# A change to a kernel

A Trainium2 kernel in Tile. Each change is traced through the code before it is run; then its result is given, and at the end why.

## The inputs

From the reference program:

~~~python
D_MODEL = 1024
BATCH = 1
SEQ = 1024
DEPTH = 2
DEC_BATCH = 8
DEC_SEQ = 16
PAST_LEN = 128
CHUNK = 64
N_MIXERS = 2
N_A_LAYERS = (DEPTH + 1) // 2
N_B_LAYERS = DEPTH // 2
CONV_WIDTH = 4
EPS = 1e-6
D_RNN = D_MODEL
LRU_BLOCKS = 4
LRU_BLOCK_W = D_RNN // LRU_BLOCKS
LRU_C = 8.0
SSD_EXPAND = 2
D_INNER = SSD_EXPAND * D_MODEL
SSD_HEAD_DIM = 64
SSD_HEADS = D_INNER // SSD_HEAD_DIM
SSD_GROUPS = 4
SSD_HPG = SSD_HEADS // SSD_GROUPS
SSD_STATE = 128
SSD_GN = SSD_GROUPS * SSD_STATE
SSD_CONV_DIM = D_INNER + 2 * SSD_GN
SSD_IN_DIM = D_INNER + SSD_CONV_DIM + SSD_HEADS
D_FF = -(-8 * D_MODEL // (3 * 256)) * 256
kernel_name = 'hybrid_rglru_ssd_stream_step'
~~~

The reference program's inputs, by name, type and shape:

~~~text
x_prompt: float32 [1, 1024, 1024]
x_sample: float32 [8, 16, 1024]
state_lru_conv: float32 [1, 8, 3, 1024]
state_lru_h: float32 [1, 8, 1024]
state_ssd_conv: float32 [1, 8, 3, 3072]
state_ssd: float32 [1, 8, 32, 64, 128]
norm_mix_pre: float32 [2, 1024]
norm_mix_post: float32 [2, 1024]
norm_ffn_pre: float32 [2, 1024]
norm_ffn_post: float32 [2, 1024]
lru_w_in: float32 [1, 1024, 2048]
lru_conv_w: float32 [1, 4, 1024]
lru_conv_b: float32 [1, 1024]
lru_w_r: float32 [1, 4, 256, 256]
lru_b_r: float32 [1, 4, 256]
lru_w_i: float32 [1, 4, 256, 256]
lru_b_i: float32 [1, 4, 256]
lru_lambda: float32 [1, 1024]
lru_w_out: float32 [1, 1024, 1024]
ssd_w_in: float32 [1, 1024, 5152]
ssd_conv_w: float32 [1, 4, 3072]
ssd_conv_b: float32 [1, 3072]
ssd_dt_bias: float32 [1, 32]
ssd_a_log: float32 [1, 32]
ssd_d: float32 [1, 32]
ssd_norm: float32 [1, 2048]
ssd_w_out: float32 [1, 2048, 1024]
ffn_w_gate: float32 [2, 1024, 2816]
ffn_w_up: float32 [2, 1024, 2816]
ffn_w_down: float32 [2, 2816, 1024]
~~~

## The kernel

This version passes the check below. Parts that the changes do not touch are left out, as marked.

~~~python
from contextlib import ExitStack
import numpy as np
import concourse.bass as bass
import concourse.tile as tile
from concourse import bass_utils, mybir
from concourse._compat import with_exitstack
F32 = mybir.dt.float32
F32R = mybir.dt.float32r
AF = mybir.ActivationFunctionType
ALU = mybir.AluOpType
P = 128
D = 1024
KD = 8
SEQ, NS, LS = 1024, 8, 16
T = SEQ + NS * LS
TB, NTB = 384, 3
NQ = SEQ + NS * (LS + 3)
NPAD = NQ + 3
QC = NQ // 3
SQ0 = SEQ + 3
RW = 1180
DFF = 2816
NFF = DFF // P
NGF = NFF // 2
DIN = 2048
NG, HPG, HD, NST = 4, 8, 64, 128
NH = NG * HPG
NT = T // P
NC = SEQ // P
EPS = 1e-6
MUL, ADD, SUB, MIN, MAX = ALU.mult, ALU.add, ALU.subtract, ALU.min, ALU.max
def plan():
    u = [("rec", 0), ("rec", 1), ("rec", 2), ("rec", 3), ("gate", 0), ("rec", 4), ("rec", 5), ("gate", 1),
         ("rec", 6), ("gate", 2), ("rec", 7), ("gbr", 0), ("gbr", 1), ("gate", 3)]
    u += [("gbr", m) for m in range(2, 8)]
    u += [("lout", m) for m in range(8)]
    def ffn(l):
        r = []
        for b in range(NGF):
            r += [("fg", l, 2 * b), ("fu", l, 2 * b)]
            if 1 <= b < NGF - 1:
                r += [("fd", l, b - 1, 0), ("fd", l, b - 1, 1)]
            r += [("fg", l, 2 * b + 1), ("fu", l, 2 * b + 1)]
        return r + [("fd", l, b, h) for b in (NGF - 2, NGF - 1) for h in range(2)]
    u += ffn(0)
    u += [("dt",)]
    for g in range(NG):
        u += [("B", g), ("C", g)] + [("x", g, t) for t in range(4)]
    u += [("z", g, t) for g in range(NG) for t in range(4)]
    u += [("sout", s, m) for s in range(2) for m in range(KD)]
    u += ffn(1)
    return u
def lay_unit(d, w):
    def mt(a, c0):
        return a[:, c0:c0 + P].reshape(KD, P, P).transpose(1, 0, 2).reshape(P, 1024)
    k = d[0]
    if k == "rec":
        return mt(w["lru_w_in"][0], D + d[1] * P)
    if k == "gbr":
        return mt(w["lru_w_in"][0], d[1] * P)
    if k == "gate":
        r = w["lru_w_r"][0, d[1]].reshape(2, P, 256).transpose(1, 0, 2)
        i = w["lru_w_i"][0, d[1]].reshape(2, P, 256).transpose(1, 0, 2)
# ... lines 64 to 89 left out
PV = {}
# ... lines 91 to 95 left out
NPV = _o
CS = {}
# ... lines 98 to 101 left out
NCS = _o
def fm(v):
    n = v.shape[0] // P
    return v.reshape(n, P, *v.shape[1:]).swapaxes(0, 1).reshape(P, -1)
# ... lines 106 to 108 left out
    xt = np.ascontiguousarray(x.T).reshape(KD, P, T)
    wu = np.stack([lay_unit(d, w) for d in plan()])
    pv = np.zeros((P, NPV), np.float32)
    def put(n, a):
        pv[:, PV[n][0]:PV[n][1]] = a
# ... lines 114 to 137 left out
IN_SHAPES = dict(xt=(KD, P, T), wu=(len(plan()), P, 1024), pv=(P, NPV), cs=(P, NCS), scs=(24, P, 24),
                 s0=(NG, NS, P, 512))
OUT_SHAPES = dict(yt=(KD, P, T), lco=(P, KD, 27), lho=(P, KD, 9), sco=(24, P, 27), sp=(NG, P, 512),
                  ss=(NG, NS, P, 512))
def lay_outputs(r):
    y = r["yt"].reshape(D, T).T
    lco = r["lco"].transpose(1, 0, 2).reshape(D, 9, 3).transpose(1, 2, 0)
    lho = r["lho"].transpose(1, 0, 2).reshape(D, 9).T
    sco = r["sco"].reshape(3072, 9, 3).transpose(1, 2, 0)
    sp = r["sp"].transpose(0, 2, 1).reshape(1, 1, NH, HD, NST)
    ss = r["ss"].transpose(1, 0, 3, 2).reshape(1, NS, NH, HD, NST)
    c = np.ascontiguousarray
    return (c(y[:SEQ].reshape(1, SEQ, D)), c(y[SEQ:].reshape(NS, LS, D)),
            c(lco[None, :1]), c(lho[None, :1]), c(sco[None, :1]), c(sp),
            c(lco[None, 1:]), c(lho[None, 1:]), c(sco[None, 1:]), c(ss))
def seg(tb):
    return tb * TB, TB if tb < 2 else SEQ - 2 * TB
class Trunk:
    def __init__(self, ctx, tc, i, o):
        self.tc, self.nc, self.i, self.o = tc, tc.nc, i, o
        self.cp = ctx.enter_context(tc.tile_pool(name="cp", bufs=1))
        self.wp = ctx.enter_context(tc.tile_pool(name="wp", bufs=4))
        self.ap = ctx.enter_context(tc.tile_pool(name="ap", bufs=3))
        self.rp = ctx.enter_context(tc.tile_pool(name="rp", bufs=17))
        self.tp = ctx.enter_context(tc.tile_pool(name="tp", bufs=4))
        self.sm = ctx.enter_context(tc.tile_pool(name="sm", bufs=2))
        self.pm = ctx.enter_context(tc.tile_pool(name="pm", bufs=4, space=bass.MemoryType.PSUM))
        self.px = ctx.enter_context(tc.tile_pool(name="px", bufs=4, space=bass.MemoryType.PSUM))
        self.dr = ctx.enter_context(tc.tile_pool(name="dr", bufs=1, space=bass.MemoryType.DRAM))
        self.units = plan()
        self.n_raw = self.n_prep = self.n_take = 0
# ... lines 169 to 172 left out
    def nm(self, s):
        self.uid += 1
        return f"{s}_{self.uid}"
    def get(self, pool, tag, n, dt, s, bufs=None):
        t = pool.tile([P, n], dt, tag=tag, name=self.nm(s), bufs=bufs)
        self.allocs.setdefault(tag, []).append(t.tensor.name)
        return t
    def fifo(self):
# ... lines 181 to 189 left out
        for names in self.allocs.values():
            names = sorted(names, key=first.get)
            for a, b in zip(names, names[1:]):
                for w in writers[b]:
                    self.tc.add_manual_dep(w, writers[a][0].name, info, reason="slot order")
    def row(self, dt=F32, s="row"):
        return self.get(self.rp, "row", RW, dt, s)
    def tmp(self, n=TB, dt=F32, s="tmp"):
        return self.get(self.tp, "tmp", n, dt, s)
    def psm(self):
        return self.get(self.pm, "mm", 512, F32, "mm")
    def psx(self):
        return self.get(self.px, "aux", 512, F32, "aux")
    def pair(self, s):
        t = self.get(self.ap, "big", 2 * KD * TB, F32R, s)
        return t[:, :KD * TB], t[:, KD * TB:]
    def ahead(self, raw=2, prep=2):
        nc = self.nc
        while self.n_raw < min(len(self.units), self.n_take + raw):
            t = self.get(self.wp, "wr", 1024, F32, "wr", 2)
            nc.sync.dma_start(t, self.i["wu"][self.n_raw])
            self.raws[self.n_raw] = t
            self.n_raw += 1
        while self.n_prep < min(len(self.units), self.n_take + prep):
            r = self.raws.pop(self.n_prep)
            h, l = self.get(self.wp, "wh", 1024, F32R, "wh"), self.get(self.wp, "wl", 1024, F32R, "wl")
            nc.scalar.copy(h, r)
            nc.vector.tensor_tensor(out=l, in0=r, in1=h.bitcast(F32), op=SUB)
            self.preps[self.n_prep] = (h, l)
            self.n_prep += 1
    def take(self, *want):
        assert self.units[self.n_take] == want, (self.units[self.n_take], want)
        self.n_take += 1
        self.ahead(raw=2, prep=1)
        return self.preps.pop(self.n_take - 1)
    def mm3(self, ps, wh, wl, rh, rl, first, last):
        mm = self.nc.tensor.matmul
        mm(ps, wh, rh, start=first, stop=False)
        mm(ps, wh, rl, start=False, stop=False)
        mm(ps, wl, rh, start=False, stop=last)
    def gemm(self, w, act, n=TB):
        ps = self.psm()
        (wh, wl), (rh, rl) = w, act
        for k in range(KD):
            self.mm3(ps[:, :n], wh[:, k * P:(k + 1) * P], wl[:, k * P:(k + 1) * P],
                     rh[:, k * TB:(k + 1) * TB], rl[:, k * TB:(k + 1) * TB], k == 0, k == KD - 1)
        return ps
    def sumsq(self, srcs):
        nc = self.nc
        s = self.tmp(s="ss")
        nc.scalar.activation(s, srcs[0], AF.Square)
        for a in srcs[1:]:
            q = self.tmp(s="sq")
            nc.scalar.activation(q, a, AF.Square)
            nc.vector.tensor_tensor(out=s, in0=s, in1=q, op=ADD)
        return s
    def rstd_bc(self, s, n):
        nc = self.nc
        ps = self.psx()
        for c in range(3):
            nc.tensor.matmul(ps[:, c:c + 1], s[:, c * P:(c + 1) * P], self.ones[:, 0:1], start=True, stop=True)
        r = self.get(self.sm, "rs", 8, F32, "rs", 4)
        nc.scalar.activation(r[:, 0:3], ps[:, 0:3], AF.Sqrt, bias=self.eps, scale=1.0 / n)
        nc.vector.reciprocal(r[:, 4:7], r[:, 0:3])
        dg = self.tmp(s="dg")
        for c in range(3):
            nc.vector.tensor_scalar(out=dg[:, c * P:(c + 1) * P], in0=self.ident, scalar1=r[:, 4 + c:5 + c],
                                    scalar2=None, op0=MUL)
        pb = self.psx()
        nc.tensor.matmul(pb[:, :TB], self.ones, dg, start=True, stop=True)
        return pb
    def split(self, tb, rows):
        nc = self.nc
        h, l = self.pair("yhl")
        for k in range(KD):
            d = slice(k * TB, (k + 1) * TB)
            src = rows[k][:, tb * TB:(tb + 1) * TB]
            nc.scalar.copy(h[:, d], src)
            nc.vector.tensor_tensor(out=l[:, d], in0=src, in1=h[:, d].bitcast(F32), op=SUB)
        return h, l
    def pre_norm(self, tb, rows, gi):
        nc = self.nc
        c = slice(tb * TB, (tb + 1) * TB)
        s = self.sumsq([r[:, c] for r in rows])
        pb = self.rstd_bc(s, D)
        h, l = self.pair("hn")
        for k in range(KD):
            d = slice(k * TB, (k + 1) * TB)
            t = self.tmp(s="hn")
            nc.vector.scalar_tensor_tensor(out=t, in0=rows[k][:, c], scalar=self.pv("g", gi * 8 + k), in1=pb[:, :TB],
                                           op0=MUL, op1=MUL)
            nc.scalar.copy(h[:, d], t)
            nc.vector.tensor_tensor(out=l[:, d], in0=t, in1=h[:, d].bitcast(F32), op=SUB)
        return h, l
    def boundary(self, tb, rows, xin, gpost, gpre, xout):
        nc = self.nc
        c = slice(tb * TB, (tb + 1) * TB)
        s = self.sumsq([r[:, c] for r in rows])
        pb = self.rstd_bc(s, D)
        for k in range(KD):
            xk = self.get(self.tp, "xk", TB, F32, "xk", 2)
            nc.sync.dma_start(xk, xin[k][:, c])
            r = rows[k][:, c]
            nc.vector.scalar_tensor_tensor(out=r, in0=r, scalar=self.pv("g", gpost * 8 + k), in1=pb[:, :TB],
                                           op0=MUL, op1=MUL)
            nc.gpsimd.tensor_tensor(out=r, in0=r, in1=xk, op=ADD)
            nc.sync.dma_start(xout[k][:, c], r)
        return self.pre_norm(tb, rows, gpre) if gpre is not None else None
    def pv(self, n, j, w=1):
        a = PV[n][0] + j
        return self.pvt[:, a:a + w]
    def cst(self, n):
        return self.cs[:, CS[n][0]:CS[n][1]]
    def evac_pad(self, ps, row, tb):
        nc = self.nc
        c0, n = seg(tb)
        nc.scalar.copy(row[:, 3 + c0:3 + c0 + n], ps[:, :n])
        if tb == 2:
            v = row[:, SQ0:SQ0 + 152].rearrange("p (b s) -> p b s", s=19)
            nc.scalar.copy(v[:, :, 3:19], ps[:, n:TB].rearrange("p (b s) -> p b s", s=LS))
    def pad_row(self, state):
        nc = self.nc
        row = self.row(s="pad")
        v = row[:, SQ0:SQ0 + 152].rearrange("p (b s) -> p b s", s=19)
        nc.gpsimd.memset(row[:, 0:3], 0.0)
        nc.gpsimd.tensor_copy(v[:, :, 0:3], state.rearrange("p (b s) -> p b s", s=3))
        return row
    def conv(self, row, out, cw, cb, cso):
        nc = self.nc
        v = row[:, SQ0:SQ0 + 152].rearrange("p (b s) -> p b s", s=19)
        nc.gpsimd.tensor_copy(cso[:, 0:3], row[:, SEQ:SEQ + 3])
        nc.gpsimd.tensor_copy(cso[:, 3:27].rearrange("p (b s) -> p b s", s=3), v[:, :, 16:19])
        nc.scalar.activation(out[:, :NQ], row[:, :NQ], AF.Identity, bias=cb, scale=cw[:, 0:1])
        for k in range(1, 4):
            nc.vector.scalar_tensor_tensor(out=out[:, :NQ], in0=row[:, k:k + NQ], scalar=cw[:, k:k + 1],
                                           in1=out[:, :NQ], op0=MUL, op1=ADD)
    def softplus(self, out, x, t1, t2, t3):
        nc = self.nc
        V = nc.vector
        nc.scalar.activation(t1, x, AF.Abs)
        nc.scalar.activation(t1, t1, AF.Exp, scale=-1.0)
        V.tensor_scalar(out=t2, in0=t1, scalar1=2.0, scalar2=None, op0=ADD)
        V.reciprocal(t2, t2)
        V.tensor_tensor(out=t1, in0=t1, in1=t2, op=MUL)
        V.tensor_tensor(out=t2, in0=t1, in1=t1, op=MUL)
        V.tensor_scalar(out=t3, in0=t2, scalar1=1.0 / 17, scalar2=None, op0=MUL)
        for n in (15, 13, 11, 9, 7, 5, 3):
            V.scalar_tensor_tensor(out=t3, in0=t3, scalar=1.0 / n, in1=t2, op0=ADD, op1=MUL)
        V.scalar_tensor_tensor(out=t3, in0=t3, scalar=1.0, in1=t1, op0=ADD, op1=MUL)
        V.tensor_scalar(out=t1, in0=x, scalar1=0.0, scalar2=None, op0=MAX)
        V.scalar_tensor_tensor(out=out, in0=t3, scalar=2.0, in1=t1, op0=MUL, op1=ADD)
    def lru(self, hn):
        nc = self.nc
        V, A, G = nc.vector, nc.scalar, nc.gpsimd
        lt = self.cp.tile([P, 48], F32, tag="lt", name="lt")
        nlam, spos, sneg = lt[:, 0:8], lt[:, 8:16], lt[:, 16:24]
        V.tensor_scalar(out=nlam, in0=self.pv("lam", 0, 8), scalar1=-1.0, scalar2=None, op0=MUL)
        self.softplus(spos, nlam, lt[:, 24:32], lt[:, 32:40], lt[:, 40:48])
        V.tensor_scalar(out=spos, in0=spos, scalar1=8.0, scalar2=None, op0=MUL)
        V.tensor_scalar(out=sneg, in0=spos, scalar1=-1.0, scalar2=None, op0=MUL)
        lco = self.cp.tile([P, KD * 27], F32, tag="lco", name="lco")
        lho = self.cp.tile([P, KD * 9], F32, tag="lho", name="lho")
        recs, xcs, xch, xcl = {}, {}, {}, {}
        def rec_tb(w, m, tb):
            if m not in recs:
                recs[m] = self.pad_row(self.pv("lcs", m * 24, 24))
            ps = self.gemm(w, hn[tb])
            self.evac_pad(ps, recs[m], tb)
            if tb == 2:
                xcs[m] = self.row(s="xc")
                self.conv(recs.pop(m), xcs[m], self.pv("lcw", m * 4, 4), self.pv("lcb", m), lco[:, m * 27:m * 27 + 27])
                xch[m], xcl[m] = self.row(F32R, "xch"), self.row(F32R, "xcl")
                A.copy(xch[m][:, :NQ], xcs[m][:, :NQ])
                V.tensor_tensor(out=xcl[m][:, :NQ], in0=xcs[m][:, :NQ], in1=xch[m][:, :NQ].bitcast(F32), op=SUB)
        def gate(w, k):
            wh, wl = w
            for j in range(2):
                m = 2 * k + j
                rt, it, at = self.row(s="r"), self.row(s="i"), self.row(s="a")
                for dst, o, b in ((rt, 0, "lbr"), (it, 256, "lbi")):
                    for c in range(3):
                        ps = self.psm()
                        cc = slice(c * QC, (c + 1) * QC)
                        for q in range(2):
                            ws = slice(q * 512 + o + j * P, q * 512 + o + (j + 1) * P)
                            self.mm3(ps[:, :QC], wh[:, ws], wl[:, ws], xch[2 * k + q][:, cc], xcl[2 * k + q][:, cc],
                                     q == 0, q == 1)
                        A.activation(dst[:, cc], ps[:, :QC], AF.Sigmoid, bias=self.pv(b, m))
                n = slice(0, NQ)
                A.activation(at[:, n], rt[:, n], AF.Exp, scale=sneg[:, m:m + 1])
                A.activation(rt[:, n], rt[:, n], AF.Tanh, scale=spos[:, m:m + 1])
                x = xcs[m]
                V.tensor_tensor(out=x[:, n], in0=x[:, n], in1=it[:, n], op=MUL)
                A.activation(it[:, n], at[:, n], AF.Square)
                V.scalar_tensor_tensor(out=rt[:, n], in0=it[:, n], scalar=1.0, in1=rt[:, n], op0=ADD, op1=MUL)
                A.activation(rt[:, n], rt[:, n], AF.Sqrt)
                V.tensor_tensor(out=x[:, n], in0=x[:, n], in1=rt[:, n], op=MUL)
                pa = at[:, SQ0 - 1:SQ0 + 151].rearrange("p (b s) -> p b s", s=19)[:, :, 0]
                px = x[:, SQ0 - 1:SQ0 + 151].rearrange("p (b s) -> p b s", s=19)[:, :, 0]
                G.memset(pa, 0.0)
                G.tensor_copy(px, self.pv("lh", m * 8, 8))
                V.tensor_tensor_scan(out=x[:, n], data0=at[:, n], data1=x[:, n], initial=0.0, op0=MUL, op1=ADD)
                vx = x[:, SQ0:SQ0 + 152].rearrange("p (b s) -> p b s", s=19)
                G.tensor_copy(lho[:, m * 9:m * 9 + 1], x[:, SEQ - 1:SEQ])
                G.tensor_copy(lho[:, m * 9 + 1:m * 9 + 9], vx[:, :, 15])
        def gbr_tb(w, m, tb):
            ps = self.gemm(w, hn[tb])
            t = self.tmp(s="gelu")
            A.activation(t, ps[:, :TB], AF.Gelu_apprx_tanh)
            c0, n = seg(tb)
            x = xcs[m]
            V.tensor_tensor(out=x[:, c0:c0 + n], in0=x[:, c0:c0 + n], in1=t[:, :n], op=MUL)
            if tb == 2:
                vx = x[:, SQ0:SQ0 + 152].rearrange("p (b s) -> p b s", s=19)[:, :, 0:LS]
                V.tensor_tensor(out=vx, in0=vx, in1=t[:, n:TB].rearrange("p (b s) -> p b s", s=LS), op=MUL)
        ws = [self.take("rec", m) for m in range(4)]
        for tb in range(NTB):
            for m in range(4):
                rec_tb(ws[m], m, tb)
        gate(self.take("gate", 0), 0)
        for ms, k in (((4, 5), 1), ((6,), 2), ((7,), None)):
            for m in ms:
                w = self.take("rec", m)
                for tb in range(NTB):
                    rec_tb(w, m, tb)
            if k is not None:
                gate(self.take("gate", k), k)
        nc.sync.dma_start(self.o["lco"].rearrange("p a b -> p (a b)"), lco)
        for m in (0, 1):
            w = self.take("gbr", m)
            for tb in range(NTB):
                gbr_tb(w, m, tb)
        gate(self.take("gate", 3), 3)
        nc.sync.dma_start(self.o["lho"].rearrange("p a b -> p (a b)"), lho)
        for m in (2, 3, 4, 5):
            w = self.take("gbr", m)
            for tb in range(NTB):
                gbr_tb(w, m, tb)
        ws = {m: self.take("gbr", m) for m in (6, 7)}
        gh = {}
        for tb in range(NTB):
# ... lines 431 to 446 left out
        mix = []
        res = []
        for half in range(2):
            ws = [self.take("lout", m) for m in range(4 * half, 4 * half + 4)]
            mix += [self.row(s="mix") for _ in range(4)]
            for tb in range(NTB):
                for j in range(4):
                    ps = self.gemm(ws[j], gh[tb])
                    A.copy(mix[4 * half + j][:, tb * TB:(tb + 1) * TB], ps[:, :TB])
                if half:
                    res.append(self.boundary(tb, mix, self.i["xt"], 1, 2, self.xs[0]))
        return res
    def ffn(self, l, hn, xin, xout, gpre):
        nc = self.nc
        V, A = nc.vector, nc.scalar
        acc = [None] * KD
        act = {}
        def up_tb(wg, wu, f, tb):
            if f not in act:
                act[f] = (self.row(F32R, "ah"), self.row(F32R, "al"))
            pg, pu = self.gemm(wg, hn[tb]), self.gemm(wu, hn[tb])
            t = self.tmp(s="silu")
            A.activation(t, pg[:, :TB], AF.Silu)
            V.tensor_tensor(out=t, in0=t, in1=pu[:, :TB], op=MUL)
            c = slice(tb * TB, (tb + 1) * TB)
            ah, al = act[f]
            A.copy(ah[:, c], t)
            V.tensor_tensor(out=al[:, c], in0=t, in1=ah[:, c].bitcast(F32), op=SUB)
        def down_tb(w, b, h, tb):
            wh, wl = w
            c = slice(tb * TB, (tb + 1) * TB)
            for m in range(4):
                ps = self.psm()
                for q in range(2):
                    ws = slice(q * 512 + m * P, q * 512 + (m + 1) * P)
                    ah, al = act[2 * b + q]
                    self.mm3(ps[:, :TB], wh[:, ws], wl[:, ws], ah[:, c], al[:, c], q == 0, q == 1)
                d = 4 * h + m
                if b == 0:
                    if tb == 0:
                        acc[d] = self.row(s="acc")
                    A.copy(acc[d][:, c], ps[:, :TB])
                else:
                    V.tensor_tensor(out=acc[d][:, c], in0=acc[d][:, c], in1=ps[:, :TB], op=ADD)
        for b in range(NGF):
            if b == 0:
                ws = [(self.take("fg", l, f), self.take("fu", l, f)) for f in range(2)]
                for tb in range(NTB):
                    for f in range(2):
                        up_tb(*ws[f], f, tb)
                continue
            w = self.take("fg", l, 2 * b), self.take("fu", l, 2 * b)
            for tb in range(NTB):
                up_tb(*w, 2 * b, tb)
            if b < NGF - 1:
                for h in range(2):
                    w = self.take("fd", l, b - 1, h)
                    for tb in range(NTB):
                        down_tb(w, b - 1, h, tb)
            w = self.take("fg", l, 2 * b + 1), self.take("fu", l, 2 * b + 1)
            for tb in range(NTB):
                up_tb(*w, 2 * b + 1, tb)
        last = [(b, h) for b in (NGF - 2, NGF - 1) for h in range(2)]
        ws = [self.take("fd", l, b, h) for b, h in last]
        res = []
        for tb in range(NTB):
            for w, (b, h) in zip(ws, last):
                down_tb(w, b, h, tb)
            res.append(self.boundary(tb, acc, xin, l * 4 + 3, gpre, xout))
        return res
    def dt_prep(self, w, hn):
        nc = self.nc
        V, A, G = nc.vector, nc.scalar, nc.gpsimd
        raw = self.row(s="dtr")
        for tb in range(NTB):
            ps = self.gemm(w, hn[tb])
            A.copy(raw[:NH, tb * TB:(tb + 1) * TB], ps[:NH, :TB])
        pt = self.psx()
        for c in range(NT):
            nc.tensor.transpose(pt[:, c * NH:(c + 1) * NH], raw[:NH, c * P:(c + 1) * P], self.ident[:NH, :NH])
        n = NT * NH
        q = self.row(s="dtq")
        dt, acs, dec, bd = (q[:, j * n:(j + 1) * n] for j in range(4))
        bds = self.cp.tile([P, NS * NH], F32, tag="bds", name="bds")
        r1 = self.row(s="dt1")
        t1, t2, t3, xr = (r1[:, j * n:(j + 1) * n] for j in range(4))
        V.tensor_tensor(out=xr.rearrange("p (c h) -> p c h", h=NH), in0=pt[:, :n].rearrange("p (c h) -> p c h", h=NH),
                        in1=self.pv("dtb", 0, NH).unsqueeze(1).to_broadcast([P, NT, NH]), op=ADD)
        self.softplus(dt, xr, t1, t2, t3)
        a = t2[:, :NH]
        A.activation(a, self.pv("alog", 0, NH), AF.Exp)
        dA = xr
        V.scalar_tensor_tensor(out=dA.rearrange("p (c h) -> p c h", h=NH), in0=dt.rearrange("p (c h) -> p c h", h=NH),
                               scalar=-1.0, in1=a.unsqueeze(1).to_broadcast([P, NT, NH]), op0=MUL, op1=MUL)
        k = NC * NH
        pa = self.psx()
        nc.tensor.matmul(pa[:, :k], self.cst("U"), dA[:, :k], start=True, stop=True)
        nc.tensor.matmul(pa[:, k:n], self.cst("Ub"), dA[:, k:n], start=True, stop=True)
        A.copy(acs, pa[:, :n])
        pb = self.psx()
        nc.tensor.matmul(pb[:, :k], self.ones, dA[:, :k], start=True, stop=True)
        nc.tensor.matmul(pb[:, k:n], self.cst("bones"), dA[:, k:n], start=True, stop=True)
        V.tensor_tensor(out=dec, in0=pb[:, :n], in1=acs, op=SUB)
        A.activation(dec, dec, AF.Exp)
        A.activation(bd[:, :k], pb[:, :k], AF.Exp)
        dm = t3[:, :NS * NH]
        for b in range(NS):
            V.tensor_scalar(out=dm[:, b * NH:(b + 1) * NH], in0=dA[:, k:n], scalar1=self.cst("sm")[:, b:b + 1],
                            scalar2=None, op0=MUL)
        pc = self.psx()
        nc.tensor.matmul(pc[:, :NS * NH], self.ones, dm, start=True, stop=True)
        A.activation(bds[:, :NS * NH], pc[:, :NS * NH], AF.Exp)
        aT = self.row(s="aT")
        for c in range(NT):
            if c % 4 == 0:
                pd = self.psx()
            nc.tensor.matmul(pd[:NH, (c % 4) * P:(c % 4 + 1) * P], dA[:, c * NH:(c + 1) * NH],
                             self.cst("U" if c < NC else "Ub"), start=True, stop=True)
            if c % 4 == 3 or c == NT - 1:
                c0 = c // 4 * 4
                A.copy(aT[:NH, c0 * P:(c + 1) * P], pd[:NH, :(c + 1 - c0) * P])
        nc.sync.dma_start(self.acd, aT[:NH, :T])
        return dt, acs, dec, bd, bds
    def core(self, g, q5):
        nc = self.nc
        V, A, G, M = nc.vector, nc.scalar, nc.gpsimd, nc.tensor
        dt, acs, dec, bd, bds = q5
        srow = self.row(s="S")
        for c in range(NT):
# ... lines 576 to 638 left out
            if not smp:
                pst = self.psx()
                M.matmul(pst, btok, xw, start=True, stop=True)
                if c == 0:
                    S = srow[:, 0:512]
                    A.copy(S, pst)
                else:
# ... lines 646 to 649 left out
                    S = S2
# ... lines 651 to 655 left out
                    V.tensor_scalar(out=bm, in0=btok, scalar1=self.cst("sm")[:, b:b + 1], scalar2=None, op0=MUL)
# ... lines 657 to 664 left out
    def ssd(self, hn, xin, xout):
        nc = self.nc
        V, A, G = nc.vector, nc.scalar, nc.gpsimd
        recs = {}
        def conv_tb(w, g, a, tb):
            mt = a * 4 + g if a == 4 else (20 + g if a == 5 else g * 4 + a)
            if (g, a) not in recs:
                st = self.get(self.sm, "cst", 24, F32, "cst", 4)
                nc.sync.dma_start(st, self.i["scs"][mt])
                recs[g, a] = self.pad_row(st)
            ps = self.gemm(w, hn[tb])
            r = recs[g, a]
            self.evac_pad(ps, r, tb)
            if tb == 2:
                xc = self.row(s="xc")
                co = self.get(self.sm, "cso", 27, F32, "cso", 4)
                self.conv(r, xc, self.pv("scw", mt * 4, 4), self.pv("scb", mt), co)
                nc.sync.dma_start(self.o["sco"][mt], co)
                A.activation(r[:, :SEQ], xc[:, :SEQ], AF.Silu)
                vx = xc[:, SQ0:SQ0 + 152].rearrange("p (b s) -> p b s", s=19)[:, :, 0:LS]
                A.activation(r[:, SEQ:T].rearrange("p (b s) -> p b s", s=LS), vx, AF.Silu)
                slot = {4: 0, 5: 1}.get(a, a + 2)
                nc.sync.dma_start(self.xbc[g][:, slot, :], r[:, :T])
                recs.pop((g, a))
        names = lambda g: [(("B", g), 4), (("C", g), 5)] + [(("x", g, t), t) for t in range(4)]
        q5 = self.dt_prep(self.take("dt"), hn)
        todo = [chunk for g in range(NG) for chunk in [self.core(g, q5)] * NT]
        credit = 0
        def advance(n, g_ready):
            nonlocal credit
            credit = min(credit + n, 3)
            while credit >= 1 and self.core_done < g_ready * NT:
                next(todo[self.core_done], None)
                self.core_done += 1
                credit -= 1
        for g in range(NG):
            us = names(g)
            if g == 0:
                ws = [(self.take(*n), a) for n, a in us[:3]]
                for tb in range(NTB):
                    for w, a in ws:
                        conv_tb(w, g, a, tb)
                us = us[3:]
            for n, a in us:
                w = self.take(*n)
                for tb in range(NTB):
                    conv_tb(w, g, a, tb)
                advance(1.5, g)
        for g in range(NG):
            ss = self.row(s="ssq")
            ys = []
            for t in range(4):
                advance(1.5, NG)
                w = self.take("z", g, t)
                y = self.row(s="y")
                ys.append(y)
                nc.sync.dma_start(y[:, :T], self.ysc[g][:, t, :])
                for tb in range(NTB):
                    c = slice(tb * TB, (tb + 1) * TB)
                    ps = self.gemm(w, hn[tb])
                    z = self.tmp(s="z")
                    A.activation(z, ps[:, :TB], AF.Silu)
                    V.tensor_tensor(out=y[:, c], in0=y[:, c], in1=z, op=MUL)
                    if t == 0:
                        A.activation(ss[:, c], y[:, c], AF.Square)
                    else:
                        q = self.tmp(s="ysq")
                        A.activation(q, y[:, c], AF.Square)
                        V.tensor_tensor(out=ss[:, c], in0=ss[:, c], in1=q, op=ADD)
            for tb in range(NTB):
                c = slice(tb * TB, (tb + 1) * TB)
                pb = self.rstd_bc(ss[:, c], 512)
                for t in range(4):
                    V.scalar_tensor_tensor(out=ys[t][:, c], in0=ys[t][:, c], scalar=self.pv("sng", g * 4 + t),
                                           in1=pb[:, :TB], op0=MUL, op1=MUL)
            for t in range(4):
                nc.sync.dma_start(self.ysc2[g][:, t, :], ys[t][:, :T])
        acc, res = [], []
        for s in range(2):
            yr = []
            for t in range(KD):
                r = self.row(s="yr")
                nc.sync.dma_start(r[:, :T], self.ysc2[2 * s + t // 4][:, t % 4, :])
                yr.append(r)
            yh = [self.split(tb, yr) for tb in range(NTB)]
            for half in range(2):
                ms = range(4 * half, 4 * half + 4)
                ws = [self.take("sout", s, m) for m in ms]
                for tb in range(NTB):
                    c = slice(tb * TB, (tb + 1) * TB)
                    for w, m in zip(ws, ms):
                        ps = self.gemm(w, yh[tb])
                        if s == 0:
                            if tb == 0:
                                acc.append(self.row(s="acc"))
                            A.copy(acc[m][:, c], ps[:, :TB])
                        else:
                            V.tensor_tensor(out=acc[m][:, c], in0=acc[m][:, c], in1=ps[:, :TB], op=ADD)
                    if s and half:
                        res.append(self.boundary(tb, acc, xin, 5, 6, xout))
        return res
    def run(self):
        nc = self.nc
        self.pvt = self.cp.tile([P, NPV], F32, tag="pv", name="pvt")
        self.cs = self.cp.tile([P, NCS], F32, tag="cs", name="cs")
        self.eps = self.cp.tile([P, 1], F32, tag="eps", name="eps")
        self.ident, self.ones = self.cst("ident"), self.cst("ones")
        nc.gpsimd.memset(self.eps, EPS)
        self.xs = [[self.dr.tile([P, T], F32, tag=f"xs{j}{k}", name=f"xs{j}{k}") for k in range(KD)]
                   for j in range(3)]
        self.xbc = [self.dr.tile([P, 6, T], F32, tag=f"xbc{g}", name=f"xbc{g}") for g in range(NG)]
        self.ysc = [self.dr.tile([P, 4, T], F32, tag=f"ysc{g}", name=f"ysc{g}") for g in range(NG)]
        self.ysc2 = [self.dr.tile([P, 4, T], F32, tag=f"ysd{g}", name=f"ysd{g}") for g in range(NG)]
        self.acd = self.dr.tile([NH, T], F32, tag="acd", name="acd")
        nc.sync.dma_start(self.cs, self.i["cs"])
        nc.sync.dma_start(self.pvt, self.i["pv"])
        xr = [self.row(s="x") for _ in range(KD)]
        for tb in range(NTB):
            c = slice(tb * TB, (tb + 1) * TB)
            for k in range(KD):
                nc.sync.dma_start(xr[k][:, c], self.i["xt"][k][:, c])
            if tb == 0:
                self.ahead()
        hn = [self.pre_norm(tb, xr, 0) for tb in range(NTB)]
        hn = self.lru(hn)
        hn = self.ffn(0, hn, self.xs[0], self.xs[1], 4)
        hn = self.ssd(hn, self.xs[1], self.xs[2])
        self.ffn(1, hn, self.xs[2], self.o["yt"], None)
        assert self.n_take == len(self.units)
        self.fifo()
@with_exitstack
def trunk_kernel(ctx: ExitStack, tc: tile.TileContext, ins: dict, outs: dict):
    Trunk(ctx, tc, ins, outs).run()
def kernel(**inputs):
    import concourse.bacc as bacc
    nc = bacc.Bacc("TRN2", target_bir_lowering=False, num_devices=1)
    arrays = lay_inputs(inputs)
    ins = {n: nc.dram_tensor(f"in_{n}", a.shape, F32, kind="ExternalInput").ap() for n, a in arrays.items()}
    outs = {n: nc.dram_tensor(f"out_{n}", s, F32, kind="ExternalOutput").ap() for n, s in OUT_SHAPES.items()}
    with tile.TileContext(nc) as tc:
        trunk_kernel(tc, ins, outs)
    r = bass_utils.run_bass_kernel_spmd(nc, [{f"in_{n}": a for n, a in arrays.items()}], core_ids=[0])
    return lay_outputs({n: np.asarray(r.results[0][f"out_{n}"]) for n in OUT_SHAPES})
~~~

## The check

Each version is built for the chip and then run in the instruction-level simulator with its race detector on. The run must end, and the outputs must be finite and agree with the reference within bounds. A version can fail by a data race, a semaphore race, a deadlock, NaN or inf, wrong values, a read of memory that it has not written, or a refusal by the build. The simulator fills memory that was never written with NaN and refuses most reads of bytes that still belong to an earlier tile. Tile gives a tile its slot at its first write; tiles of one tag take their slots in the order in which the code first writes them, while other ready work may be reordered; a deadlock over slots is found when the kernel is built.

## Change 1, to the kernel above

~~~diff
--- before.py
+++ after.py
@@ -30,18 +30,18 @@
 EPS = 1e-6
 MUL, ADD, SUB, MIN, MAX = ALU.mult, ALU.add, ALU.subtract, ALU.min, ALU.max
 def plan():
-    u = [("rec", 0), ("rec", 1), ("rec", 2), ("rec", 3), ("gate", 0), ("rec", 4), ("rec", 5), ("gate", 1),
-         ("rec", 6), ("gate", 2), ("rec", 7), ("gbr", 0), ("gbr", 1), ("gate", 3)]
+    u = [("rec", 0), ("rec", 1), ("rec", 2), ("rec", 3), ("gate", 0), ("rec", 4), ("gate", 1),
+         ("rec", 5), ("rec", 6), ("gate", 2), ("rec", 7), ("gbr", 0), ("gbr", 1), ("gate", 3)]
     u += [("gbr", m) for m in range(2, 8)]
     u += [("lout", m) for m in range(8)]
     def ffn(l):
         r = []
         for b in range(NGF):
             r += [("fg", l, 2 * b), ("fu", l, 2 * b)]
-            if 1 <= b < NGF - 1:
+            if b:
                 r += [("fd", l, b - 1, 0), ("fd", l, b - 1, 1)]
             r += [("fg", l, 2 * b + 1), ("fu", l, 2 * b + 1)]
-        return r + [("fd", l, b, h) for b in (NGF - 2, NGF - 1) for h in range(2)]
+        return r + [("fd", l, NGF - 1, h) for h in range(2)]
     u += ffn(0)
     u += [("dt",)]
     for g in range(NG):
@@ -159,7 +159,7 @@
         self.wp = ctx.enter_context(tc.tile_pool(name="wp", bufs=4))
         self.ap = ctx.enter_context(tc.tile_pool(name="ap", bufs=3))
         self.rp = ctx.enter_context(tc.tile_pool(name="rp", bufs=17))
-        self.tp = ctx.enter_context(tc.tile_pool(name="tp", bufs=4))
+        self.tp = ctx.enter_context(tc.tile_pool(name="tp", bufs=6))
         self.sm = ctx.enter_context(tc.tile_pool(name="sm", bufs=2))
         self.pm = ctx.enter_context(tc.tile_pool(name="pm", bufs=4, space=bass.MemoryType.PSUM))
         self.px = ctx.enter_context(tc.tile_pool(name="px", bufs=4, space=bass.MemoryType.PSUM))
@@ -234,6 +234,20 @@
             self.mm3(ps[:, :n], wh[:, k * P:(k + 1) * P], wl[:, k * P:(k + 1) * P],
                      rh[:, k * TB:(k + 1) * TB], rl[:, k * TB:(k + 1) * TB], k == 0, k == KD - 1)
         return ps
+    def split(self, tb, srcs, scale=None):
+        nc = self.nc
+        h, l = self.pair("hl")
+        for k in range(KD):
+            d = slice(k * TB, (k + 1) * TB)
+            if scale is None:
+                nc.scalar.copy(h[:, d], srcs[k])
+                nc.vector.tensor_tensor(out=l[:, d], in0=srcs[k], in1=h[:, d].bitcast(F32), op=SUB)
+            else:
+                g = self.pv("g", scale * 8 + k)
+                nc.scalar.activation(h[:, d], srcs[k], AF.Copy, scale=g)
+                nc.vector.scalar_tensor_tensor(out=l[:, d], in0=srcs[k], scalar=g, in1=h[:, d].bitcast(F32),
+                                               op0=MUL, op1=SUB)
+        return h, l
     def sumsq(self, srcs):
         nc = self.nc
         s = self.tmp(s="ss")
@@ -241,60 +255,63 @@
         for a in srcs[1:]:
             q = self.tmp(s="sq")
             nc.scalar.activation(q, a, AF.Square)
-            nc.vector.tensor_tensor(out=s, in0=s, in1=q, op=ADD)
+            nc.gpsimd.tensor_tensor(out=s, in0=s, in1=q, op=ADD)
         return s
     def rstd_bc(self, s, n):
         nc = self.nc
+        V = nc.vector
         ps = self.psx()
         for c in range(3):
             nc.tensor.matmul(ps[:, c:c + 1], s[:, c * P:(c + 1) * P], self.ones[:, 0:1], start=True, stop=True)
-        r = self.get(self.sm, "rs", 8, F32, "rs", 4)
-        nc.scalar.activation(r[:, 0:3], ps[:, 0:3], AF.Sqrt, bias=self.eps, scale=1.0 / n)
-        nc.vector.reciprocal(r[:, 4:7], r[:, 0:3])
+        r = self.get(self.sm, "rs", 16, F32, "rs", 2)
+        v, q, y, t = (r[:, 4 * j:4 * j + 3] for j in range(4))
+        V.tensor_scalar(out=v, in0=ps[:, 0:3], scalar1=1.0 / n, scalar2=EPS, op0=MUL, op1=ADD)
+        nc.scalar.activation(q, v, AF.Sqrt)
+        V.reciprocal(y, q)
+        V.tensor_tensor(out=t, in0=y, in1=y, op=MUL)
+        V.tensor_tensor(out=t, in0=t, in1=v, op=MUL)
+        V.tensor_scalar(out=t, in0=t, scalar1=-0.5, scalar2=1.5, op0=MUL, op1=ADD)
+        V.tensor_tensor(out=y, in0=y, in1=t, op=MUL)
         dg = self.tmp(s="dg")
         for c in range(3):
-            nc.vector.tensor_scalar(out=dg[:, c * P:(c + 1) * P], in0=self.ident, scalar1=r[:, 4 + c:5 + c],
-                                    scalar2=None, op0=MUL)
+            V.tensor_scalar(out=dg[:, c * P:(c + 1) * P], in0=self.ident, scalar1=y[:, c:c + 1],
+                            scalar2=None, op0=MUL)
         pb = self.psx()
         nc.tensor.matmul(pb[:, :TB], self.ones, dg, start=True, stop=True)
         return pb
-    def split(self, tb, rows):
-        nc = self.nc
-        h, l = self.pair("yhl")
+    def load_x(self, tb, src):
+        ts = []
+        for k0 in range(0, KD, 3):
+            r = self.row(s="x")
+            for k in range(k0, min(k0 + 3, KD)):
+                t = r[:, (k - k0) * TB:(k - k0 + 1) * TB]
+                self.nc.sync.dma_start(t, src[k][:, tb * TB:(tb + 1) * TB])
+                ts.append(t)
+        return ts
+    def pre(self, tb, srcs, gi):
+        if tb == 0:
+            self.rs = self.row(s="rstd")
+        hl = self.split(tb, srcs, gi)
+        pb = self.rstd_bc(self.sumsq(srcs), D)
+        self.nc.scalar.copy(self.rs[:, tb * TB:(tb + 1) * TB], pb[:, :TB])
+        return hl
+    def boundary(self, tb, rows, xin, gpost, gpre, xout):
+        nc = self.nc
+        c = slice(tb * TB, (tb + 1) * TB)
+        xt = self.load_x(tb, xin)
+        pb = self.rstd_bc(self.sumsq([r[:, c] for r in rows]), D)
         for k in range(KD):
-            d = slice(k * TB, (k + 1) * TB)
-            src = rows[k][:, tb * TB:(tb + 1) * TB]
-            nc.scalar.copy(h[:, d], src)
-            nc.vector.tensor_tensor(out=l[:, d], in0=src, in1=h[:, d].bitcast(F32), op=SUB)
-        return h, l
-    def pre_norm(self, tb, rows, gi):
-        nc = self.nc
-        c = slice(tb * TB, (tb + 1) * TB)
-        s = self.sumsq([r[:, c] for r in rows])
-        pb = self.rstd_bc(s, D)
-        h, l = self.pair("hn")
-        for k in range(KD):
-            d = slice(k * TB, (k + 1) * TB)
-            t = self.tmp(s="hn")
-            nc.vector.scalar_tensor_tensor(out=t, in0=rows[k][:, c], scalar=self.pv("g", gi * 8 + k), in1=pb[:, :TB],
-                                           op0=MUL, op1=MUL)
-            nc.scalar.copy(h[:, d], t)
-            nc.vector.tensor_tensor(out=l[:, d], in0=t, in1=h[:, d].bitcast(F32), op=SUB)
-        return h, l
-    def boundary(self, tb, rows, xin, gpost, gpre, xout):
-        nc = self.nc
-        c = slice(tb * TB, (tb + 1) * TB)
-        s = self.sumsq([r[:, c] for r in rows])
-        pb = self.rstd_bc(s, D)
-        for k in range(KD):
-            xk = self.get(self.tp, "xk", TB, F32, "xk", 2)
-            nc.sync.dma_start(xk, xin[k][:, c])
             r = rows[k][:, c]
             nc.vector.scalar_tensor_tensor(out=r, in0=r, scalar=self.pv("g", gpost * 8 + k), in1=pb[:, :TB],
                                            op0=MUL, op1=MUL)
-            nc.gpsimd.tensor_tensor(out=r, in0=r, in1=xk, op=ADD)
-            nc.sync.dma_start(xout[k][:, c], r)
-        return self.pre_norm(tb, rows, gpre) if gpre is not None else None
+            nc.vector.tensor_tensor(out=xt[k], in0=xt[k], in1=r, op=ADD)
+            nc.sync.dma_start(xout[k][:, c], xt[k])
+        return self.pre(tb, xt, gpre) if gpre is not None else None
+    def scaled(self, out, ps, tb, lo=0, hi=TB):
+        i, r = ps[:, lo:hi], self.rs[:ps.shape[0], tb * TB + lo:tb * TB + hi]
+        if len(out.shape) == 3:
+            i, r = (a.rearrange("p (b s) -> p b s", s=LS) for a in (i, r))
+        self.nc.vector.tensor_tensor(out=out, in0=i, in1=r, op=MUL)
     def pv(self, n, j, w=1):
         a = PV[n][0] + j
         return self.pvt[:, a:a + w]
@@ -303,10 +320,10 @@
     def evac_pad(self, ps, row, tb):
         nc = self.nc
         c0, n = seg(tb)
-        nc.scalar.copy(row[:, 3 + c0:3 + c0 + n], ps[:, :n])
+        self.scaled(row[:, 3 + c0:3 + c0 + n], ps, tb, 0, n)
         if tb == 2:
             v = row[:, SQ0:SQ0 + 152].rearrange("p (b s) -> p b s", s=19)
-            nc.scalar.copy(v[:, :, 3:19], ps[:, n:TB].rearrange("p (b s) -> p b s", s=LS))
+            self.scaled(v[:, :, 3:19], ps, tb, n, TB)
     def pad_row(self, state):
         nc = self.nc
         row = self.row(s="pad")
@@ -395,7 +412,8 @@
         def gbr_tb(w, m, tb):
             ps = self.gemm(w, hn[tb])
             t = self.tmp(s="gelu")
-            A.activation(t, ps[:, :TB], AF.Gelu_apprx_tanh)
+            self.scaled(t, ps, tb)
+            A.activation(t, t, AF.Gelu_apprx_tanh)
             c0, n = seg(tb)
             x = xcs[m]
             V.tensor_tensor(out=x[:, c0:c0 + n], in0=x[:, c0:c0 + n], in1=t[:, :n], op=MUL)
@@ -407,7 +425,7 @@
             for m in range(4):
                 rec_tb(ws[m], m, tb)
         gate(self.take("gate", 0), 0)
-        for ms, k in (((4, 5), 1), ((6,), 2), ((7,), None)):
+        for ms, k in (((4,), 1), ((5, 6), 2), ((7,), None)):
             for m in ms:
                 w = self.take("rec", m)
                 for tb in range(NTB):
@@ -466,9 +484,11 @@
                 act[f] = (self.row(F32R, "ah"), self.row(F32R, "al"))
             pg, pu = self.gemm(wg, hn[tb]), self.gemm(wu, hn[tb])
             t = self.tmp(s="silu")
-            A.activation(t, pg[:, :TB], AF.Silu)
+            self.scaled(t, pg, tb)
+            A.activation(t, t, AF.Silu)
             V.tensor_tensor(out=t, in0=t, in1=pu[:, :TB], op=MUL)
             c = slice(tb * TB, (tb + 1) * TB)
+            V.tensor_tensor(out=t, in0=t, in1=self.rs[:, c], op=MUL)
             ah, al = act[f]
             A.copy(ah[:, c], t)
             V.tensor_tensor(out=al[:, c], in0=t, in1=ah[:, c].bitcast(F32), op=SUB)
@@ -498,21 +518,23 @@
             w = self.take("fg", l, 2 * b), self.take("fu", l, 2 * b)
             for tb in range(NTB):
                 up_tb(*w, 2 * b, tb)
+            for h in range(2):
+                wd = self.take("fd", l, b - 1, h)
+                for tb in range(NTB):
+                    down_tb(wd, b - 1, h, tb)
+            w = self.take("fg", l, 2 * b + 1), self.take("fu", l, 2 * b + 1)
             if b < NGF - 1:
+                for tb in range(NTB):
+                    up_tb(*w, 2 * b + 1, tb)
+        wd = [self.take("fd", l, NGF - 1, h) for h in range(2)]
+        res = []
+        for j in range(NTB + 1):
+            if j < NTB:
+                up_tb(*w, NFF - 1, j)
+            if j:
                 for h in range(2):
-                    w = self.take("fd", l, b - 1, h)
-                    for tb in range(NTB):
-                        down_tb(w, b - 1, h, tb)
-            w = self.take("fg", l, 2 * b + 1), self.take("fu", l, 2 * b + 1)
-            for tb in range(NTB):
-                up_tb(*w, 2 * b + 1, tb)
-        last = [(b, h) for b in (NGF - 2, NGF - 1) for h in range(2)]
-        ws = [self.take("fd", l, b, h) for b, h in last]
-        res = []
-        for tb in range(NTB):
-            for w, (b, h) in zip(ws, last):
-                down_tb(w, b, h, tb)
-            res.append(self.boundary(tb, acc, xin, l * 4 + 3, gpre, xout))
+                    down_tb(wd[h], NGF - 1, h, j - 1)
+                res.append(self.boundary(j - 1, acc, xin, l * 4 + 3, gpre, xout))
         return res
     def dt_prep(self, w, hn):
         nc = self.nc
@@ -520,7 +542,7 @@
         raw = self.row(s="dtr")
         for tb in range(NTB):
             ps = self.gemm(w, hn[tb])
-            A.copy(raw[:NH, tb * TB:(tb + 1) * TB], ps[:NH, :TB])
+            self.scaled(raw[:NH, tb * TB:(tb + 1) * TB], ps[:NH], tb)
         pt = self.psx()
         for c in range(NT):
             nc.tensor.transpose(pt[:, c * NH:(c + 1) * NH], raw[:NH, c * P:(c + 1) * P], self.ident[:NH, :NH])
@@ -723,7 +745,8 @@
                     c = slice(tb * TB, (tb + 1) * TB)
                     ps = self.gemm(w, hn[tb])
                     z = self.tmp(s="z")
-                    A.activation(z, ps[:, :TB], AF.Silu)
+                    self.scaled(z, ps, tb)
+                    A.activation(z, z, AF.Silu)
                     V.tensor_tensor(out=y[:, c], in0=y[:, c], in1=z, op=MUL)
                     if t == 0:
                         A.activation(ss[:, c], y[:, c], AF.Square)
@@ -746,7 +769,7 @@
                 r = self.row(s="yr")
                 nc.sync.dma_start(r[:, :T], self.ysc2[2 * s + t // 4][:, t % 4, :])
                 yr.append(r)
-            yh = [self.split(tb, yr) for tb in range(NTB)]
+            yh = [self.split(tb, [r[:, tb * TB:(tb + 1) * TB] for r in yr]) for tb in range(NTB)]
             for half in range(2):
                 ms = range(4 * half, 4 * half + 4)
                 ws = [self.take("sout", s, m) for m in ms]
@@ -767,9 +790,7 @@
         nc = self.nc
         self.pvt = self.cp.tile([P, NPV], F32, tag="pv", name="pvt")
         self.cs = self.cp.tile([P, NCS], F32, tag="cs", name="cs")
-        self.eps = self.cp.tile([P, 1], F32, tag="eps", name="eps")
         self.ident, self.ones = self.cst("ident"), self.cst("ones")
-        nc.gpsimd.memset(self.eps, EPS)
         self.xs = [[self.dr.tile([P, T], F32, tag=f"xs{j}{k}", name=f"xs{j}{k}") for k in range(KD)]
                    for j in range(3)]
         self.xbc = [self.dr.tile([P, 6, T], F32, tag=f"xbc{g}", name=f"xbc{g}") for g in range(NG)]
@@ -778,14 +799,12 @@
         self.acd = self.dr.tile([NH, T], F32, tag="acd", name="acd")
         nc.sync.dma_start(self.cs, self.i["cs"])
         nc.sync.dma_start(self.pvt, self.i["pv"])
-        xr = [self.row(s="x") for _ in range(KD)]
+        xt = []
         for tb in range(NTB):
-            c = slice(tb * TB, (tb + 1) * TB)
-            for k in range(KD):
-                nc.sync.dma_start(xr[k][:, c], self.i["xt"][k][:, c])
+            xt.append(self.load_x(tb, self.i["xt"]))
             if tb == 0:
                 self.ahead()
-        hn = [self.pre_norm(tb, xr, 0) for tb in range(NTB)]
+        hn = [self.pre(tb, xt[tb], 0) for tb in range(NTB)]
         hn = self.lru(hn)
         hn = self.ffn(0, hn, self.xs[0], self.xs[1], 4)
         hn = self.ssd(hn, self.xs[1], self.xs[2])
~~~

### Trace

1. The diff in its order, hunk by hunk.
   - `plan()`: moves `("rec", 5)` after `("gate", 1)`; in `ffn`, the `fd` units of block b-1 now follow for every b ≥ 1, and only the two of `NGF - 1` trail.
   - `tp`: 4 to 6 bufs.
   - New `split(tb, srcs, scale)`: fills a `big` pair, optionally multiplied by `g`.
   - `sumsq`: the add moves from VectorE to GpSimd. `rstd_bc`: a refinement step; `rs` tile is 16 wide with 2 bufs.
   - `load_x`: three `row` tiles per block. `pre`: takes a `row` for `self.rs` at tb 0. `boundary`: adds into the loaded `xt`; tag `xk` goes.
   - `scaled`: PSUM times `self.rs`. Used in `evac_pad`, `gbr_tb`, `up_tb`, `dt_prep` and the z loop.
   - `lru`: order of `rec`/`gate` groups.
   - `ffn`: the tail interleaves `up_tb(NFF - 1, j)`, `down_tb(j - 1)` and `boundary(j - 1)`.
   - `ssd`: `split` gets slices. `run`: `eps` goes, the x rows come from `load_x`.

2. Does the unit order still match `take`? `lru` with `((4,), 1), ((5, 6), 2), ((7,), None)` takes rec 4, gate 1, rec 5, rec 6, gate 2, rec 7, gbr 0, gbr 1, gate 3, which is the list. In `ffn`, b = 0 takes fg0, fu0, fg1, fu1. For b = 1 the order is fg2, fu2, fd(0,0), fd(0,1), fg3, fu3. For b = 10 it is fg20, fu20, fd(9,0), fd(9,1), fg21, fu21, followed by fd(10,0), fd(10,1). All agree; the assertion in `take` holds.

3. Space in SBUF. Two more `tmp` slots add 2 × 384 × 4 = 3072 bytes; the removed `xk` tag frees 2 × 1536 = 3072. `rs` goes from 4 × 8 to 2 × 16 floats, before padding. `eps` is gone. There is no growth.

4. Do the `row` slots (17) suffice in `lru`, now that `self.rs` is held? After `gate(0)`: xc 0-3 are 4, xch/xcl of 2 and 3 are 4, `rs` is 1, total 9. `rec 4` adds three lasting rows: 12. `gate(1)` adds r, i, a: 15. After it: 5 xc, 2 of block 4, `rs`: 8. `rec 5` gives 11, `rec 6` with its pad peaks at 15 and settles at 14. `gate(2)` adds 3: exactly 17. The second j waits for the first j's rows, whose accessors do not need the second. Then 10 remain, `rec 7` peaks at 14, and `gate(3)` reaches 13 + 3 = 16. At the start, 9 x rows and one `rs` are live, and `pre` frees the x rows. The count does not close a cycle.

5. Rows in `ffn`. In the middle, b = 5: 8 acc, act 8, 9 and 10 as 6 rows, `rs` 1, giving 15. In the tail: 8 acc, act 20 and 21 as 4, old `rs` 1, `load_x` 3, new `rs` 1, giving 17. The next `load_x` needs the three x rows of the previous block, whose readers (`split`, `sumsq`, DMA out) need no later row. No slot deadlock appears.

6. Weight slots. At the tail `w` holds 2 units and `wd` 2, which is 4 of 4 for `wh` and for `wl`. The prefetched `dt` unit takes a slot only after `w` is last read at j = 2; nothing before that needs `dt`. That prefetch does not block the tail's own weights.

7. Operand legality. The Trainium skill's PSUM page denies GpSimd any PSUM access. `sumsq` gives GpSimd `s` and `q`, both SBUF tmps. `scaled` has one PSUM input `i` and one SBUF input `r` on VectorE, within the same page's limit of one PSUM tensor. In `up_tb`, `in0=t, in1=pu[:, :TB]` also has one. `dt_prep` passes `ps[:NH]`, so `self.rs[:32, ...]` matches 32 partitions. In `evac_pad` at tb 2 the tail is 256:384, 128 columns, split as 8 × 16 on both inputs and on `v[:, :, 3:19]`.

8. Is the deferred factor right? `split` with `scale` gives h + l = x·g, and the product is multiplied by rstd per token column. In `up_tb`, `t` is silu(pg·rs)·pu·rs, which is correct. In `rstd_bc`, v = ms + EPS, y = 1/sqrt(v), and y·(1.5 − 0.5·v·y²) is the right step. `r` slices 0:3, 4:7, 8:11 and 12:15 do not overlap.

9. `load_x`: k = 0..7 in rows of 3, 3 and 2 blocks of 384; the widest end is 1152, below `RW` 1180. Each block read later was written by its DMA. `boundary` adds into `xt[k]` in place, and `pre` then reads `xt`, so `split` sees the residual sum.

10. Who writes `self.rs` before each read? In `run`, `pre(0)` creates it, and `pre(0..2)` write columns 0:384, 384:768 and 768:1152. All three calls precede `lru`. `rec` and `gbr` read that row.

11. The next writer is the `lout` loop: `boundary(tb, mix, ..., 1, 2, ...)` calls `pre(tb, xt, 2)`, and `if tb == 0: self.rs = self.row(s="rstd")` rebinds the name. The `lout` loop itself does not use `scaled`, so nothing of the old row is wanted between the three calls. `ssd` ends likewise: its last loop uses `yh` from `split` without scale. These places close.

12. Is the same true of the `ffn` tail? Here a user of `self.rs` and the rebinding share one loop. For `ffn(0)`, `gpre` is 4, so `boundary` does call `pre`. By hand:
   - j = 0: `up_tb(*w, 21, 0)` reads row R1, columns 0:384. `if j:` is false.
   - j = 1: `up_tb(*w, 21, 1)` reads R1, columns 384:768. Then `boundary(0)` calls `pre(0, xt, 4)`: `self.rs` becomes a new row R2, and only R2 columns 0:384 are written by `self.nc.scalar.copy(self.rs[:, tb * TB:(tb + 1) * TB], pb[:, :TB])`.
   - j = 2: `up_tb(*w, 21, 2)` runs `self.scaled(t, pg, tb)`, which reads `self.rs[:, 768:1152]`. `self.rs` is R2. Columns 768:1152 of R2 are written only by `pre(2)`, reached at j = 3. Even `boundary(1)` follows this read.

13. Could a dependency delay the read until `pre(2)`? Dependencies are recorded in the order of the code: the read comes first and the write of those columns later, which is a write after a read. The read is ordered before the only write that could supply it. The second multiply, `in1=self.rs[:, c]`, has the same fault.

14. What do these bytes hold? R2 gets its slot at the write of columns 0:384. All 17 row slots were used in `lru` and earlier `ffn` blocks, so columns 768:1152 still belong to an earlier tile of that slot, or were never written in R2's name. Either way the simulator rejects the read, before a wrong value could spread. In `ffn(1)` `gpre` is `None`, so `self.rs` stays and the fault occurs once, in layer 0.

15. Remaining places: `dt_prep`, `conv_tb` (through `evac_pad`) and the z loop read R2 after `pre(2)` and are fine. No other printed line uses `self.eps`; parts of `core` are left out and are not guessed at.

16. Weighing: steps 2 to 9 leave no build fault on the printed lines, with the 17-row peaks the tightest. Step 12 is certain on every schedule, since the Python name is rebound while the code is emitted. The forecast is a refused read of `self.rs` columns 768:1152 in the last `up_tb` of `ffn(0)`.

Verdict before the run: it reads memory that it has not written, or goes out of bounds (chance of passing: 3 in 100).

### Result

The version read memory that it had not written, or went out of bounds.

~~~text
RuntimeError: Attempt to read data for sbuf tensor rstd_1142_9804 (id: 634) accessed memory that's potentially conflicting with
  - ah_1041_8962 (line 177, id: 583)
~~~

## Trying a fix

Step 12 found this: `rstd_1142_9804` is its R2, and `ah_1041_8962` is the earlier row whose bytes the read meets. A repair must keep R1 for every `up_tb` of one call. Saving it in `ffn` covers both multiplies; the `lout` and `ssd` rebindings have no such reader.

~~~diff
--- before.py
+++ after.py
@@ -479,4 +479,5 @@
         V, A = nc.vector, nc.scalar
         acc = [None] * KD
+        rs = self.rs
         act = {}
         def up_tb(wg, wu, f, tb):
@@ -485,9 +486,9 @@
             pg, pu = self.gemm(wg, hn[tb]), self.gemm(wu, hn[tb])
             t = self.tmp(s="silu")
-            self.scaled(t, pg, tb)
+            c = slice(tb * TB, (tb + 1) * TB)
+            V.tensor_tensor(out=t, in0=pg[:, :TB], in1=rs[:, c], op=MUL)
             A.activation(t, t, AF.Silu)
             V.tensor_tensor(out=t, in0=t, in1=pu[:, :TB], op=MUL)
-            c = slice(tb * TB, (tb + 1) * TB)
-            V.tensor_tensor(out=t, in0=t, in1=self.rs[:, c], op=MUL)
+            V.tensor_tensor(out=t, in0=t, in1=rs[:, c], op=MUL)
             ah, al = act[f]
             A.copy(ah[:, c], t)
~~~

The local `rs` is bound before any `boundary` of the call, so both multiplies read fully written columns. R1 now lives until `up_tb` at j = 2. With 8 acc, 4 act, 3 x rows and R2 that makes 17 of 17 rows; the next x rows wait only for readers of the previous ones, none of which needs R1. A fault in the left-out lines of `core`, hidden until now, is the main remaining risk. Chance of passing: 85 in 100.

The patched version passed the check.

The run passed, so the patched version builds and agrees with the reference; it was not run on a chip. The patch cures the fault: both multiplies keep R1, and none of the change is given up. "the next x rows wait only for readers of the previous ones" is not exact: once `up_tb` at j = 2 has read R1, its slot serves them too. No cycle follows. The printed code shows no other place to mend.

## Why change 1 failed

The deciding rule is in the code and the stated check: a method reads `self.rs` when it is called, so it gets whichever row the name holds then, and that row's columns must be written by then. Before the change there was no shared row of factors: `pre_norm` multiplied the factor into the pair that it returned, and `up_tb` took the factor only through that pair. A chip would be harmed (not run): the last 384 token columns of unit 21 would be scaled by stale bytes of another tile, with no completion wait able to supply the right ones.

The trace in hindsight. The forecast was right. Step 12 decided it by unrolling the tail to j = 2, and the message confirms step 14: the bytes belonged to an earlier tile, here an `ah` row. The recounts hold: 17 rows at `gate(2)`, 3072 bytes added and 3072 freed. Step 13 rests on Tile recording dependencies in code order; the result agrees. The slot doubts of steps 4 to 6 are settled for the build, since both versions reached the simulator, including the patched version, which keeps the old row to j = 2. Step 15 leaves `core` unjudged; the passing run covers it in the simulator only.

To carry over. When a loop is changed so that a consumer of a shared attribute runs beside the producer of the next layer's value, unroll it and check which tile the attribute names at each read, and which columns of that tile are written by then.
